# A change to a kernel

A Trainium2 kernel in raw Bass. Each change is traced through the code before it is run; then its result is given, and at the end why.

## The inputs

From the reference program:

~~~python
D_MODEL = 1024
BATCH = 1
SEQ = 256
DEPTH = 2
P_DIM = 256
NORM_EPS = 1e-6
MLA_HEADS = 8
MLA_Q_RANK = 384
MLA_KV_RANK = 256
MLA_NOPE = 64
MLA_ROPE = 32
MLA_V = 64
ROPE_THETA = 10000.0
Q_BLOCK = 128
DIL_CONFIGS = ((128, 1), (512, 4), (2048, 16))
DIL_GROUPS = len(DIL_CONFIGS)
DIL_HEADS_PER_GROUP = 8
DIL_HEADS = DIL_GROUPS * DIL_HEADS_PER_GROUP
DIL_HEAD_DIM = 64
DIL_WIDTH = DIL_HEADS * DIL_HEAD_DIM
D_FF = 3584
N_EXPERTS = 8
TOP_K = 2
D_EXPERT = 3584
N_DENSE_LAYERS = (DEPTH + 1) // 2
N_MOE_LAYERS = DEPTH // 2
IN_WIDTHS = (MLA_Q_RANK, MLA_KV_RANK, MLA_ROPE, DIL_WIDTH, DIL_WIDTH, DIL_WIDTH, D_MODEL, D_MODEL)
D_IN = sum(IN_WIDTHS)
kernel_name = "hybrid_mla_dilated_moe_ple"
_drawn_inputs = setup_inputs
def setup_inputs(seed: int = 0) -> dict:
    key = jax.random.key(seed)
    keys = jax.random.split(key, 32)
    counter = iter(range(32))
    nk = lambda: keys[next(counter)]
    w = lambda shape, fan_in: jax.random.normal(nk(), shape, jnp.float32) * (fan_in ** -0.5)
    gain = lambda shape: 1.0 + 0.05 * jax.random.normal(nk(), shape, jnp.float32)
    start = jax.random.randint(nk(), (BATCH, 1), 0, 1024, dtype=jnp.int32)
    positions = start + jnp.arange(SEQ, dtype=jnp.int32)[None, :]
    return {
        "x": jax.random.normal(nk(), (BATCH, SEQ, D_MODEL), jnp.float32),
        "p": jax.random.normal(nk(), (DEPTH, BATCH, SEQ, P_DIM), jnp.float32),
        "positions": positions,
        "attn_norm": gain((DEPTH, D_MODEL)),
        "w_in": w((DEPTH, D_MODEL, D_IN), D_MODEL),
        "q_norm": gain((DEPTH, MLA_Q_RANK)),
        "w_uq": w((DEPTH, MLA_Q_RANK, MLA_HEADS * (MLA_NOPE + MLA_ROPE)), MLA_Q_RANK),
        "kv_norm": gain((DEPTH, MLA_KV_RANK)),
        "w_ukv": w((DEPTH, MLA_KV_RANK, MLA_HEADS * (MLA_NOPE + MLA_V)), MLA_KV_RANK),
        "w_br_mla": w((DEPTH, MLA_HEADS * MLA_V, D_MODEL), MLA_HEADS * MLA_V),
        "w_br_dil": w((DEPTH, DIL_HEADS_PER_GROUP * DIL_HEAD_DIM, D_MODEL), DIL_HEADS_PER_GROUP * DIL_HEAD_DIM),
        "w_out": w((DEPTH, D_MODEL, D_MODEL), D_MODEL),
        "ffn_norm": gain((DEPTH, D_MODEL)),
        "dense_w_gate": w((N_DENSE_LAYERS, D_MODEL, D_FF), D_MODEL),
        "dense_w_up": w((N_DENSE_LAYERS, D_MODEL, D_FF), D_MODEL),
        "dense_w_down": w((N_DENSE_LAYERS, D_FF, D_MODEL), D_FF),
        "router_w": w((N_MOE_LAYERS, D_MODEL, N_EXPERTS), D_MODEL),
        "router_b": 0.01 * jax.random.normal(nk(), (N_MOE_LAYERS, N_EXPERTS), jnp.float32),
        "moe_w_gate": w((N_MOE_LAYERS, N_EXPERTS, D_MODEL, D_EXPERT), D_MODEL),
        "moe_w_up": w((N_MOE_LAYERS, N_EXPERTS, D_MODEL, D_EXPERT), D_MODEL),
        "moe_w_down": w((N_MOE_LAYERS, N_EXPERTS, D_EXPERT, D_MODEL), D_EXPERT),
        "ple_norm": gain((DEPTH, D_MODEL)),
        "ple_w_gate": w((DEPTH, D_MODEL, D_MODEL), D_MODEL),
        "ple_w_proj": w((DEPTH, P_DIM, D_MODEL), P_DIM),
        "final_norm": gain((D_MODEL,)),
    }
def setup_inputs(seed=0):
    import zlib
    import numpy as np
    out = dict(_drawn_inputs(seed))
    spreads = {}
    factors = {'q_norm': 4.904, 'kv_norm': 3.171, 'router_b': 22.25, 'ple_norm': 3.361}
    for name, (base, spread) in spreads.items():
        noise = np.random.default_rng([zlib.crc32(name.encode()), seed]).standard_normal(out[name].shape)
        drawn = base * np.exp(spread * noise) if base else spread * noise
        out[name] = __import__('jax').numpy.asarray(drawn.astype(out[name].dtype))
    for name, factor in factors.items():
        out[name] = (out[name] * factor).astype(out[name].dtype)
    return out
~~~

## The kernel

This version passes the check below. Parts that the changes do not touch are left out, as marked.

~~~python
from contextlib import ExitStack
import numpy as np
import concourse.bass as bass
from concourse import mybir
F32 = mybir.dt.float32
F32R = mybir.dt.float32r
I32 = mybir.dt.int32
U32 = mybir.dt.uint32
ALU = mybir.AluOpType
ACT = mybir.ActivationFunctionType
AX = mybir.AxisListType
P = 128
D = 1024
S = 256
T = S // P
KD = D // P
CH = 512
# ... lines 18 to 25 left out
NF = FF // CH
NE = 8
# ... lines 28 to 31 left out
UPF = 12
# ... lines 33 to 47 left out
MLA_BATCHES = [(0, 0, 4), (0, 4, 4), (1, 0, 2), (1, 2, 2), (1, 4, 2), (1, 6, 2)]
DIL_BATCHES = [(t, h) for h in range(DH) for t in range(T)]
NB_M = len(MLA_BATCHES)
# ... lines 51 to 64 left out
def trunk_kernel(nc, x, p, positions, attn_norm, q_norm, kv_norm, ffn_norm, router_w, router_b, ple_norm,
                 final_norm, stream, out):
    ctx = ExitStack()
    with ctx:
        ctx.enter_context(nc.allow_non_contiguous_dma(reason="small transposing loads of positions"))
        base = (nc.sbuf_base + 63) // 64 * 64
# ... lines 71 to 73 left out
        def at(name, shape, dtype, offset):
            return nc.alloc_sbuf_tensor_at(name, shape, dtype=dtype, offset=offset)
# ... lines 76 to 88 left out
        xs = sb("xs", [P, T, D])
# ... lines 90 to 95 left out
        ident = sb("ident", [P, P])
        iota = sb("iota", [P, P])
# ... lines 98 to 106 left out
        rx = sb("rx", [P, 9, T])
        rq8 = sb("rq", [P, 2, T])
# ... lines 109 to 119 left out
        Tr = region(20480)
# ... lines 121 to 137 left out
        hnat = at("hnat", [P, T, D], F32, Tr)
# ... lines 139 to 164 left out
        hs_hi = at("hs_hi", [P, KD, P], F32R, Dr + 16384)
        hs_lo = at("hs_lo", [P, KD, P], F32R, Dr + 20480)
        e_sig = at("e_sig", [P, CH], F32, Dr + 24576)
        e_act = at("e_act", [P, CH], F32, Dr + 26624)
        eaT_hi = at("eaT_hi", [P, 4, P], F32R, Dr + 28672)
# ... lines 170 to 175 stand in the diff
        rw = at("rw", [P, KD, NE], F32, rt0)
        rw_hl = at("rw_hl", [P, KD, 2, NE], F32R, rt0 + 256)
        rb = at("rb", [P, NE], F32, rt0 + 768)
        lg = at("lg", [P, T, NE], F32, rt0 + 800)
        mx8 = at("mx8", [P, T, 8], F32, rt0 + 864)
# ... lines 181 to 183 left out
        oh2 = at("oh2", [P, T, NE], F32, rt0 + 1120)
        mask = at("mask", [P, T, NE], F32, rt0 + 1184)
        gts = at("gts", [P, T, NE], F32, rt0 + 1248)
        slot = at("slot", [P, T, NE], F32, rt0 + 1312)
        dv = at("dv", [P, T], F32, rt0 + 1376)
# ... lines 189 to 196 stand in the diff
        psg = at("psg", [P, T, D], F32, Dr)
        pp = (o_mla, o_dil)
        ps = ctx.enter_context(nc.psum_tensor("ps", [P, 8, CH], F32))
        def sem(name):
            return ctx.enter_context(nc.semaphore(name))
        raw_in = [sem(f"raw_in{j}") for j in range(RAW)]
        hi_done = sem("hi_done")
        lo_done = sem("lo_done")
        used = sem("used")
        LO0, US0 = 2 * RAW, RING
# ... lines 207 to 213 stand in the diff
        class Norm:
            def __init__(self, k):
                self.sq = n_sq
                self.hn = n_hn
                self.ms, self.rs, self.k = n_ms, n_rs, k
# ... lines 219 to 257 left out
                                                          ("sig", "t1", "act", "tr", "hi", "lo", "xadd"))
        (r_w, r_log, r_v, r_sg, r_msk, r_rank, r_np, hn_h, hn_l) = (sem("r_" + n) for n in (
            "w", "log", "v", "sg", "msk", "rank", "np", "hnh", "hnl"))
        (e_sigd, e_t1, e_actd, e_tr, e_hi, e_lo, e_sel, e_gath, e_hsh, e_hsl, e_st, e_stev, e_yhi, e_ylo,
# ... lines 262 to 267 stand in the diff
        def pair_blocks(b0, rows=P):
            return ps[0:rows, b0:b0 + 2, :].rearrange("p t (k j) -> p t k j", j=P)
        def od_half(dst, g):
            return dst[:, 2 * g:2 * g + 2, :].rearrange("p k (t j) -> p t k j", t=T)
# ... lines 272 to 285 left out
        def lat_groups(dst):
            ds, banks = [], []
# ... lines 288 to 307 left out
        def _(sp):
            xv = x.rearrange("a (t p) d -> p (a t) d", p=P)
            sp.dma_start(xs[:, :, 0:CH], xv[:, :, 0:CH]).then_inc(x_in, 16)
# ... lines 311 to 314 left out
            sp.dma_start(xs[:, :, CH:D], xv[:, :, CH:D]).then_inc(x1_in, 16)
            sp.dma_start(gain[:, CH:D], attn_norm[0, CH:D].partition_broadcast(P)).then_inc(gain1_in, 16)
            def load(s, src, ds=0):
                sp.wait_ge(lo_done, 2 * s + 2 + ds)
# ... lines 319 to 346 left out
        def _(g):
# ... lines 348 to 356 left out
            def link(ins):
                gl[0] += 1
                ins.then_inc(g_link, 1)
                g.wait_ge(g_link, gl[0])
# ... lines 361 to 363 left out
            def power_attn(i):
                n = layers[i].n1
                link(power(n))
                g.tensor_tensor(rq8[:, i, :], rx[:, n.k, :], eighth[:], ALU.mult).then_inc(n.rs, 1)
            def power_lat(n):
                g.wait_ge(n.ms, n.k + 1)
                g.tensor_tensor(rstd[:], ms[:, 0:4], nhalf[:, 0:4], ALU.pow).then_inc(n.rs, 1)
# ... lines 371 to 377 left out
            g.sem_inc(const_ok, 1)
# ... lines 379 to 390 left out
            g.sem_inc(const_ok, 1)
# ... lines 392 to 397 left out
            def dist_masks():
                g.wait_ge(trig_ok, 1)
                for m in range(DG):
                    link(g.affine_select(out=dist[:, m, :], in_=dist[:, m, :], compare_op=ALU.is_ge, fill=BIG,
                                         base=P, pattern=[[-1, 256]], channel_multiplier=1))
                link(g.affine_select(out=dist[:, 0, :], in_=dist[:, 0, :], compare_op=ALU.is_ge, fill=BIG,
                                     base=0, pattern=[[1, 256]], channel_multiplier=-1))
            def rotate(dst, t, n):
                x1, x2 = dst[:, :, 0:16], dst[:, :, 16:32]
                c = cos[:, t, :].unsqueeze(1).to_broadcast([P, n, 16])
                s = sin[:, t, :].unsqueeze(1).to_broadcast([P, n, 16])
                g.tensor_tensor(rt[:, 0, 0:n, :], x1, c, ALU.mult)
                g.tensor_tensor(rt[:, 1, 0:n, :], x2, s, ALU.mult)
                g.tensor_tensor(rt[:, 2, 0:n, :], x2, c, ALU.mult)
# ... lines 412 to 417 stand in the diff
                    g.wait_ge(y.n1.hn, y.n1.g + 4)
                    load_gain(ffn_norm[i])
                    power_attn(i)
                power_lat(y.nl)
# ... lines 422 to 431 left out
                g.sem_inc(y.rope_q, 1)
                for t in range(T):
                    link(g.tensor_copy(knat[:, t, :, NOPE:HQK], krope[:, t, :].unsqueeze(1).to_broadcast([P, MH, ROPE])))
                g.sem_inc(y.rope_k, 1)
                g.wait_ge(y.nl.hn, y.nl.g + 4)
# ... lines 437 to 444 left out
                if i == 0:
                    link(power(y.n2))
                    g.tensor_tensor(r2[:], rx[:, y.n2.k, :], rx[:, y.n2.k, :], ALU.mult).then_inc(y.n2.rs, 1)
                else:
# ... lines 449 to 454 stand in the diff
            power(nfin).then_inc(nfin.rs, 1)
        @block.scalar
        def _(a):
            cur = [0]
            def split_to(n, dyn=0, de=0, kinds=None):
                while cur[0] < n:
                    u = cur[0]
                    s = u // 2
                    if u == 0:
                        a.wait_ge(raw0_in, 16)
                    else:
                        a.wait_ge(raw_in[s % RAW], 16 * (s // RAW + 1) + de)
                    a.wait_ge(used, dyn + u + 1)
                    src, dst = unit_views(u, raw, hi)
                    a.activation(dst, src, ACT.Copy).then_inc(hi_done, 1)
                    cur[0] += 1
            def square_lat(n):
                for j, (src, spare) in enumerate(lat_pairs()):
                    a.activation(spare, src, ACT.Square, accum_out=ss[:, j:j + 1]).then_inc(n.sq, 1)
            def square(n, h, sem=None, base=0):
                for j in (2 * h, 2 * h + 1):
                    t = groups[j][1]
                    if sem is None:
                        a.wait_ge(n.hn, n.g + j + 1)
                    else:
                        a.wait_ge(sem, base + j + 1)
                    a.activation(junk[:, j, :], xs[:, t, CH * h:CH * h + CH], ACT.Square,
                                 accum_out=ss[:, j:j + 1]).then_inc(n.sq, 1)
            def round_groups(trs, his, dsts, banks, base=0):
                for j, (dst, bank) in enumerate(zip(dsts, banks)):
                    a.wait_ge(trs, base + j + 1)
                    a.activation(dst, bank, ACT.Copy).then_inc(his, 1)
            def hT_round(n, h):
                dsts, banks = hT_groups(hT_hi)
                for j in (2 * h, 2 * h + 1):
                    a.wait_ge(n.tr, n.g + j + 1)
                    a.activation(dsts[j], banks[j], ACT.Copy).then_inc(n.hi, 1)
            def scale_ready(n):
                a.wait_ge(n.rs, n.k + 1)
            def col(n, t):
                return rx[:, n.k, t:t + 1]
            def done(u, dyn=0):
                a.wait_ge(used, dyn + u + 1 + US0)
            def attn(i, dyn=0, de=0):
# ... lines 499 to 510 left out
                for t in range(T):
                    a.activation(lat[:, t, CH:LAT + ROPE], ps[:, t, 0:160], ACT.Copy,
                                 scale=col(y.n1, t)).then_inc(y.ev_act, 1)
# ... lines 514 to 519 left out
                for j in range(3):
# ... lines 521 to 525 left out
                    for t in range(T):
                        a.activation(vd[:, t, CH * j:CH * j + CH], ps[:, 2 * (j % 2) + t, :], ACT.Copy,
                                     scale=col(y.n1, t)).then_inc(y.ev_act, 1)
# ... lines 529 to 549 left out
                def chunk_evac(j):
# ... lines 551 to 554 left out
                    for t in range(T):
                        a.activation(chunk[:, j % 2, t, :], ps[:, bank + t, :], ACT.Copy,
                                     scale=rq8[:, i, t:t + 1] if j < 3 else col(y.n1, t)).then_inc(y.ev_act, 1)
                def exps(n):
# ... lines 559 to 561 left out
                    nh, w = (MLA_BATCHES[n][2], 128 * (MLA_BATCHES[n][0] + 1)) if n < NB_M else (
# ... lines 563 to 582 left out
                def gate_evac(j, func, sig):
                    done(b + U_G + 4 * j + 3)
                    for t in range(T):
                        a.activation(gates[:, j // 2, t, CH * (j % 2):CH * (j % 2) + CH], ps[:, GATE_BANKS[t], :], func,
                                     scale=col(y.n1, t)).then_inc(sig, 1)
# ... lines 588 to 629 left out
                his, banks = hT_groups(hT_hi)
# ... lines 631 to 650 left out
            def ple_gate(i, c, dyn=0):
# ... lines 652 to 654 left out
                for t in range(T):
                    a.activation(psg[:, t, CH * c:CH * c + CH], ps[:, 4 + 2 * c + t, :], ACT.Sigmoid,
                                 scale=col(y.n3, t)).then_inc(y.pev_act, 1)
# ... lines 658 to 663 left out
            def f_sigmoid(u, dyn, n):
                a.wait_ge(used, dyn + u + 1 + US0)
                a.activation(f_sig[:, 0, :], ps[:, 0, :], ACT.Sigmoid, scale=col(layers[0].n2, 0))
                a.activation(f_sig[:, 1, :], ps[:, 1, :], ACT.Sigmoid, scale=col(layers[0].n2, 1)).then_inc(f_sigd, 1)
            def f_round(n):
                a.wait_ge(f_tr, n)
                a.activation(tok_blocks(faT_hi, 4), pair_blocks(6), ACT.Copy).then_inc(f_hi, 1)
# ... lines 671 to 675 left out
            with a.Fori(0, NF - 1) as j:
                ub = b + 8
                dj, dr = j * UPF, j * 16
# ... lines 679 to 709 left out
            n2 = layers[1].n2
            scale_ready(n2)
            for t in range(T):
                a.activation(hn_hi[:, t, :], hnat[:, t, :], ACT.Copy, scale=col(n2, t)).then_inc(hn_h, 1)
# ... lines 714 to 716 left out
            a.activation(w12[:, 1, :], dv[:], ACT.Sigmoid, scale=-1.0).then_inc(r_sg, 1)
            proj_out(1)
            a.wait_ge(r_np, 1)
            npv = a.value_load(npass[0:1, 0:1], min_val=1, max_val=2)
            b = FF0[1]
# ... lines 722 to 736 stand in the diff
                    split_to(ub + 7, dyn, dr)
                    a.wait_ge(e_actd, ch + 1)
                    done(ub + 3, dyn)
# ... lines 740 to 787 stand in the diff
            cur[0] = g0
            split_to(g0 + 3, **kw)
            hT_round(n3, 0)
# ... lines 791 to 800 left out
            for t in range(T):
                m = hnat[:, t, 0:CH]
                a.activation(m, m, ACT.Copy, scale=col(nfin, t)).then_inc(fin_act, 1)
        @block.vector
        def _(v):
            cur = [0]
            vl = [0]
            def link(ins):
                vl[0] += 1
                ins.then_inc(v_link, 1)
                v.wait_ge(v_link, vl[0])
            def split_to(n, dyn=0):
                while cur[0] < n:
                    u = cur[0]
                    v.wait_ge(hi_done, dyn + u + 1)
                    src, h = unit_views(u, raw, hi)
                    _, dst = unit_views(u, raw, lo)
                    v.tensor_tensor(dst, src, h, ALU.subtract).then_inc(lo_done, 1)
                    cur[0] += 1
            def done(u, dyn=0):
                v.wait_ge(used, dyn + u + 1 + US0)
            def lat_norm(n, ngain):
                v.wait_ge(n.sq, n.g + 4)
                v.tensor_scalar(ms[:, 0:2], ss[:, 0:2], 1.0 / QR, EPS, ALU.mult, ALU.add)
                v.tensor_scalar(ms[:, 2:4], ss[:, 2:4], 1.0 / KVR, EPS, ALU.mult, ALU.add).then_inc(n.ms, 1)
                v.wait_ge(n.rs, n.k + 1)
                v.wait_ge(glat_in, ngain)
                for c0, c1, col in ((0, QR, 0), (QR, LAT, 2)):
                    for t in range(T):
                        m = lat[:, t, c0:c1]
                        v.scalar_tensor_tensor(out=m, in0=m, scalar=rstd[:, col + t:col + t + 1], in1=glat[:, c0:c1],
                                               op0=ALU.mult, op1=ALU.mult).then_inc(n.hn, 1)
            def x_gain(n, j):
                h, t = groups[j][0], groups[j][1]
                c = slice(CH * h, CH * h + CH)
                v.tensor_tensor(hnat[:, t, c], xs[:, t, c], gain[:, c], ALU.mult).then_inc(n.hn, 1)
# ... lines 837 to 893 left out
            def attn(i, dyn=0):
# ... lines 895 to 930 left out
                def prep(n):
# ... lines 932 to 935 left out
                    if n < NB_M:
                        t, h0, nh = MLA_BATCHES[n]
# ... lines 938 to 954 left out
                def normalise(n):
                    v.wait_ge(y.pv, n + 1)
                    o = ps[:, 6, :]
                    if n < NB_M:
                        t, h0, nh = MLA_BATCHES[n]
# ... lines 960 to 1162 left out
            n2 = layers[1].n2
            v.wait_ge(n2.rs, n2.k + 1)
            v.wait_ge(hn_h, 1)
            v.scalar_tensor_tensor(out=hn_lo[:, 0, :], in0=hnat[:, 0, :], scalar=col(n2, 0), in1=hn_hi[:, 0, :],
                                   op0=ALU.mult, op1=ALU.subtract).then_inc(hn_l, 1)
# ... lines 1168 to 1179 left out
            v.tensor_tensor(dv[:], mx8[:, :, 0], mx8[:, :, 1], ALU.subtract).then_inc(r_v, 1)
# ... lines 1181 to 1184 left out
            v.tensor_tensor(mask[:], oh1[:], oh2[:], ALU.add).then_inc(r_msk, 1)
# ... lines 1186 to 1191 left out
            link(v.scalar_tensor_tensor(out=slot[:], in0=ps[:, RANK, 0:2 * NE].rearrange("p (t e) -> p t e", e=NE),
                                        scalar=1.0, in1=mask[:], op0=ALU.add, op1=ALU.mult))
            v.tensor_scalar(slot[:], slot[:], -1.0, None, ALU.add)
            link(v.tensor_reduce(tot[:], ps[:, RANK, 2 * NE:3 * NE], AX.X, ALU.max))
            v.tensor_scalar(npass[:], tot[0:1, :], float(P), 1.0, ALU.is_gt, ALU.add).then_inc(r_np, 1)
# ... lines 1197 to 1203 stand in the diff
                                   op0=ALU.mult, op1=ALU.subtract).then_inc(hn_l, 1)
            v.wait_ge(r_np, 1)
            npv = v.value_load(npass[0:1, 0:1], min_val=1, max_val=2)
# ... lines 1207 to 1225 stand in the diff
                def up(ch, u, dyn):
# ... lines 1227 to 1237 stand in the diff
                                    ALU.subtract).then_inc(e_lo, 1)
# ... lines 1239 to 1297 stand in the diff
            dyn = (npv - 1) * (UPE * NE)
# ... lines 1299 to 1305 stand in the diff
            hT_rest(n3, 0)
            split_to(g0 + 3, dyn)
# ... lines 1308 to 1313 stand in the diff
            mean_square(nfin)
            v.wait_ge(nfin.rs, nfin.k + 1)
            for t in range(T):
                m = hnat[:, t, CH:D]
                v.tensor_scalar(m, m, col(nfin, t), None, ALU.mult).then_inc(fin_vec, 1)
        @block.tensor
        def _(pe):
# ... lines 1321 to 1344 left out
            def turn_tiles(src, trs, ready, base, which=(0, 1, 2, 3)):
                for j in which:
                    h, t = groups[j]
                    pe.wait_ge(ready, base + j + 1)
# ... lines 1349 to 1353 left out
            def attn(i, dyn=0):
# ... lines 1355 to 1413 left out
                def scores(n):
# ... lines 1415 to 1419 left out
                    if n < NB_M:
                        t, h0, nh = MLA_BATCHES[n]
# ... lines 1422 to 1447 left out
                def values(n):
# ... lines 1449 to 1451 left out
                    if n < NB_M:
                        t, h0, nh = MLA_BATCHES[n]
# ... lines 1454 to 1574 left out
            n2 = layers[0].n2
# ... lines 1576 to 1617 left out
            n2 = layers[1].n2
            pe.wait_ge(layers[1].plo, 1)
            pe.wait_ge(n2.lo, n2.g + 2)
# ... lines 1621 to 1624 left out
            for h in range(2):
                pe.wait_ge(n2.lo, n2.g + 2 * h + 2)
# ... lines 1627 to 1639 left out
            pe.matmul(ps[:, RANK, 2 * NE:3 * NE], ones[:], mask[:, 0, :], start=True, stop=False)
            pe.matmul(ps[:, RANK, 2 * NE:3 * NE], ones[:], mask[:, 1, :], start=False, stop=True).then_inc(r_rank, 1)
            pe.wait_ge(r_np, 1)
            npv = pe.value_load(npass[0:1, 0:1], min_val=1, max_val=2)
# ... lines 1644 to 1651 stand in the diff
                            pe.wait_ge(layers[1].pout, 4)
                        for k in range(KD):
                            for t in range(T):
                                ins = pe.matmul(ps[:, banks[k // 4], P * (k % 4):P * (k % 4) + P],
                                                src[:, t, P * k:P * k + P], sel[:, t, :], start=(t == 0), stop=(t == T - 1))
                    ins.then_inc(e_gath, 1)
                def turn(ch):
                    pe.wait_ge(e_actd, ch + 1)
                    for k in range(4):
                        ins = pe.transpose(ps[:, 6, P * k:P * k + P], e_act[:, P * k:P * k + P], ident[:])
                    ins.then_inc(e_tr, 1)
# ... lines 1663 to 1711 stand in the diff
                    unit(b + m, dq, hs_hi, hs_lo, (2, CH), 2 * m, (0,), 0, m == 0, m == 3)
# ... lines 1713 to 1739 stand in the diff
                        ins = pe.matmul(o, st, y_lo[:, CH * c:CH * c + CH], start=False, stop=True)
                    ins.then_inc(e_scat, 1)
            dyn = (npv - 1) * (UPE * NE)
            n3, g0 = layers[1].n3, PLG0[1]
            turn_tiles(hnat, n3.tr, e_hn, npv * 2, (0, 1))
# ... lines 1745 to 1749 left out
def weight_stream(w):
    stream = np.zeros((N_SLABS, P, SLAB), np.float32)
    at = [0]
# ... lines 1753 to 1783 left out
    def ffn(experts, before_last_down=None):
        steps = [(e, f) for e in experts for f in range(NF)]
# ... lines 1786 to 1824 left out
~~~

## The check

Each version is built for the chip and then run in the instruction-level simulator with its race detector on. The run must end, and the outputs must be finite and agree with the reference within bounds. A version can fail by a data race, a semaphore race, a deadlock, NaN or inf, wrong values, a read of memory that it has not written, or a refusal by the build. The simulator fills memory that was never written with NaN and refuses most reads of bytes that still belong to an earlier tile.

## Change 1, to the kernel above

~~~diff
--- before.py
+++ after.py
@@ -170,6 +170,11 @@
         eaT_lo = at("eaT_lo", [P, 4, P], F32R, Dr + 30720)
         y_hi = at("y_hi", [P, D], F32R, Dr + 32768)
         y_lo = at("y_lo", [P, D], F32R, Dr + 36864)
+        hnf = at("hnf", [P, T, D], F32, Tr + 8192)
+        hsn = at("hsn", [P, D], F32, Tr + 16384)
+        ysb = at("ysb", [P, D], F32, Tr)
+        hbuf = nc.dram_tensor("hbuf", (S + P, D), F32, kind="Internal").ap()
+        ybuf = nc.dram_tensor("ybuf", (S + P, D), F32, kind="Internal").ap()
         sel = at("sel", [P, T, P], F32R, Dr + 40960)
         selT = at("selT", [P, S], F32R, Dr + 41984)
         rt0 = Dr + 43008
@@ -189,8 +194,15 @@
         w12 = at("w12", [P, 2, T], F32, rt0 + 1408)
         tot = at("tot", [P, 1], F32, rt0 + 1440)
         npass = at("npass", [1, 1], I32, rt0 + 1472)
-        gcol = at("gcol", [P, T], F32, rt0 + 1504)
-        gslot = at("gslot", [P, 1], F32, rt0 + 1536)
+        gtok = at("gtok", [P, T, 2], F32, rt0 + 1504)
+        gcur = at("gcur", [P, 1], F32, rt0 + 1536)
+        toki = at("toki", [P, T], I32, rt0 + 1568)
+        dump = at("dump", [P, 1], F32, rt0 + 1600)
+        meta = at("meta", [P, 2], F32, rt0 + 1632)
+        found = at("found", [P, 2], F32, rt0 + 1760)
+        spare = at("spare", [P, 1], F32, rt0 + 1664)
+        idx_in = at("idx_in", [P, 1], U32, rt0 + 1696)
+        idx_out = at("idx_out", [P, 1], U32, rt0 + 1728)
         pnat = at("pnat", [P, T, PD], F32, Dr + 49152)
         peT_hi = at("peT_hi", [P, 2, S], F32R, Dr + 51200)
         peT_lo = at("peT_lo", [P, 2, S], F32R, Dr + 53248)
@@ -207,7 +219,7 @@
         x_in, x1_in, pos_in, const_ok = sem("x_in"), sem("x1_in"), sem("pos_in"), sem("const_ok")
         gain0_in, gain1_in, raw0_in = sem("gain0_in"), sem("gain1_in"), sem("raw0_in")
         gain_in, glat_in, p_in, rw_in = sem("gain_in"), sem("glat_in"), sem("p_in"), sem("rw_in")
-        v_link, g_link = sem("v_link"), sem("g_link")
+        v_link, g_link, g_past = sem("v_link"), sem("g_link"), sem("g_past")
         ang_ok, trig_ok, rot_ok = sem("ang_ok"), sem("trig_ok"), sem("rot_ok")
         n_sq, n_ms, n_rs, n_hn = sem("n_sq"), sem("n_ms"), sem("n_rs"), sem("n_hn")
         n_tr, n_hi, n_lo = sem("n_tr"), sem("n_hi"), sem("n_lo")
@@ -262,6 +274,10 @@
          e_scat, e_xadd, e_hn) = (sem("e_" + n) for n in (
              "sig", "t1", "act", "tr", "hi", "lo", "sel", "gath", "hsh", "hsl", "st", "stev", "yhi", "ylo",
              "scat", "xadd", "hn"))
+        hy_in, rows_in, rows_out, x_back, x_kept = (sem(n) for n in (
+            "hy_in", "rows_in", "rows_out", "x_back", "x_kept"))
+        e_tok, e_step, e_meta, e_found, e_gate, e_ht, e_nh, e_nl, e_y = (sem("e_" + n) for n in (
+            "tok", "step", "meta", "found", "gate", "ht", "nh", "nl", "y"))
         out_done, fin_act, fin_vec = sem("out_done"), sem("fin_act"), sem("fin_vec")
         def tok_blocks(dst, n):
             return dst[:, 0:n, :].rearrange("p k (t j) -> p t k j", t=T)
@@ -412,6 +428,58 @@
                 link(g.tensor_tensor(rt[:, 3, 0:n, :], x1, s, ALU.mult))
                 g.tensor_tensor(x1, rt[:, 0, 0:n, :], rt[:, 1, 0:n, :], ALU.subtract)
                 link(g.tensor_tensor(x2, rt[:, 2, 0:n, :], rt[:, 3, 0:n, :], ALU.add))
+            def rows_of(buf):
+                return buf[0:S, :].rearrange("(t p) d -> p t d", p=P)
+            def expert_rows(n2):
+                g.wait_ge(n2.rs, n2.k + 1)
+                g.dma_start(rows_of(ybuf), xs[:]).then_inc(hy_in, 16)
+                g.dma_start(ybuf[S:S + P, :], xs[:, 0, :]).then_inc(hy_in, 16)
+                for t in range(T):
+                    link(g.tensor_scalar(hnf[:, t, :], hnat[:, t, :], rx[:, n2.k, t:t + 1], None, ALU.mult))
+                g.dma_start(rows_of(hbuf), hnf[:]).then_inc(hy_in, 16)
+                g.dma_start(hbuf[S:S + P, :], hnf[:, 0, :]).then_inc(hy_in, 16)
+                link(g.iota(toki[:], [[P, T]], base=1, channel_multiplier=1))
+                link(g.tensor_copy(gtok[:, :, 1], toki[:]))
+                link(g.tensor_scalar(dump[:], gtok[:, 0, 1:2], float(S), None, ALU.add))
+                g.sem_inc(e_tok, 1)
+                g.wait_ge(hy_in, 64)
+                g.wait_ge(r_np, 1)
+                npv = g.value_load(npass[0:1, 0:1], min_val=1, max_val=2)
+                steps = [0]
+                with g.Fori(0, npv) as q:
+                    def past(sem, n):
+                        g.wait_ge(sem, n)
+                        g.sem_inc(g_past, 1)
+                    def turn(ins):
+                        steps[0] += 1
+                        ins.then_inc(e_step, 1)
+                        past(e_step, q * (6 * NE) + steps[0])
+                    def slots(n):
+                        past(e_found, q * NE + (n + 1))
+                        turn(g.tensor_copy(meta[:], found[:]))
+                        turn(g.tensor_scalar(spare[:], meta[:, 1:2], 0.0, None, ALU.is_equal))
+                        turn(g.tensor_tensor(spare[:], spare[:], dump[:], ALU.mult))
+                        turn(g.tensor_tensor(spare[:], spare[:], meta[:, 1:2], ALU.add))
+                        turn(g.tensor_scalar(idx_in[:], spare[:], -1.0, None, ALU.add))
+                    def take(n):
+                        turn(g.tensor_copy(idx_out[:], idx_in[:]))
+                        g.tensor_copy(gcur[:], meta[:, 0:1]).then_inc(e_gate, 1)
+                        past(e_gate, q * NE + (n + 1))
+                    slots(0)
+                    take(0)
+                    for e in range(NE - 1):
+                        slots(e + 1)
+                        g.indirect_dma_start(hsn[:], None, hbuf[:], bass.IndirectOffsetOnAxis(idx_in[:, 0:1], 0)).then_inc(rows_in, 16)
+                        past(e_y, q * (2 * NE - 2) + (2 * e + 2))
+                        g.indirect_dma_start(ybuf[:], bass.IndirectOffsetOnAxis(idx_out[:, 0:1], 0), ysb[:], None,
+                                             compute_op=ALU.add).then_inc(rows_out, 16)
+                        past(rows_out, q * (16 * NE - 16) + (16 * e + 16))
+                        take(e + 1)
+                    g.dma_start(xs[:], rows_of(ybuf)).then_inc(x_back, 16)
+                    past(e_xadd, q * 2 + 4)
+                    g.dma_start(rows_of(ybuf), xs[:]).then_inc(x_kept, 16)
+                    past(x_kept, q * 16 + 16)
+                    assert steps[0] == 6 * NE
             for i in range(2):
                 y = layers[i]
                 if i:
@@ -449,6 +517,8 @@
                     power(y.n2).then_inc(y.n2.rs, 1)
                 g.wait_ge(y.n2.hn, y.n2.g + 4)
                 load_gain(ple_norm[i])
+                if i == 1:
+                    expert_rows(y.n2)
                 g.wait_ge(y.n3.hn, y.n3.g + 4)
                 load_gain(attn_norm[1] if i == 0 else final_norm)
                 power(y.n3).then_inc(y.n3.rs, 1)
@@ -722,15 +792,20 @@
             with a.Fori(0, npv) as q:
                 dq = q * (UPE * NE)
                 rq = q * (16 * 7 * NE)
-                def gather_round(ex):
-                    a.wait_ge(e_gath, ex + 1)
+                def gather_round():
+                    a.wait_ge(e_gath, q + 1)
                     a.activation(hs_hi[:], ps[:, 6:8, :].rearrange("p b (k s) -> p (b k) s", s=P),
                                  ACT.Copy).then_inc(e_hsh, 1)
-                def step(ub, dyn, dr, ch, ex, first=False, sel_t=False, ysc=(), gath=None):
+                def rows_round(halves):
+                    for h in range(2):
+                        a.wait_ge(e_ht, halves + h + 1)
+                        a.activation(hs_hi[:, 4 * h:4 * h + 4, :], ps[:, 6 + h, :].rearrange("p (k s) -> p k s", s=P),
+                                     ACT.Copy).then_inc(e_nh, 1)
+                def step(ub, dyn, dr, ch, sel_t=False, metas=None, ysc=(), ex=None, halves=None):
                     cur[0] = ub
                     if 1 in ysc:
                         split_to(ub + 3, dyn, dr)
-                        y_round(1, ub - 1, dyn, ex)
+                        y_out(1, ub - 1, dyn, ex)
                     split_to(ub + 5, dyn, dr)
                     a.wait_ge(e_tr, ch)
                     a.activation(eaT_hi[:], ps[:, 6, :].rearrange("p (k s) -> p k s", s=P), ACT.Copy).then_inc(e_hi, 1)
@@ -740,48 +815,55 @@
                     a.activation(e_sig[:], ps[:, 0, :], ACT.Sigmoid).then_inc(e_sigd, 1)
                     split_to(ub + 10, dyn, dr)
                     if sel_t:
-                        a.wait_ge(e_st, ex + 1)
-                        a.activation(selT[:], ps[:, 7, 0:S], ACT.Copy)
-                        a.activation(gslot[:], ps[:, 7, S:S + 1], ACT.Copy).then_inc(e_stev, 1)
+                        a.wait_ge(e_st, q + 1)
+                        a.activation(selT[:], ps[:, 7, 0:S], ACT.Copy).then_inc(e_stev, 1)
+                    if metas is not None:
+                        a.wait_ge(e_meta, metas)
+                        a.activation(found[:], ps[:, 7, 0:2], ACT.Copy).then_inc(e_found, 1)
                     if 0 in ysc:
-                        y_round(0, ub + 5, dyn, ex)
+                        y_out(0, ub + 5, dyn, ex)
                     split_to(ub + 12, dyn, dr)
-                    if gath is not None:
-                        gather_round(gath)
-                def y_round(c, u, dyn, ex):
+                    if halves is not None:
+                        rows_round(halves)
+                def y_out(c, u, dyn, ex):
                     done(u, dyn)
-                    a.wait_ge(e_stev, ex + 1)
-                    a.activation(y_hi[:, CH * c:CH * c + CH], ps[:, 4 + c, :], ACT.Copy, scale=gslot[:, 0:1]).then_inc(e_yhi, 1)
+                    a.wait_ge(e_gate, ex + 1)
+                    a.activation(ysb[:, CH * c:CH * c + CH], ps[:, 4 + c, :], ACT.Copy, scale=gcur[:, 0:1]).then_inc(e_y, 1)
+                def y_round(c, u, dyn):
+                    done(u, dyn)
+                    a.wait_ge(e_gate, q * NE + NE)
+                    a.activation(y_hi[:, CH * c:CH * c + CH], ps[:, 4 + c, :], ACT.Copy, scale=gcur[:, 0:1]).then_inc(e_yhi, 1)
                 cur[0] = b
                 split_to(b + 3, dq, rq)
-                gather_round(q * NE)
+                gather_round()
                 split_to(b + 7, dq, rq)
                 done(b + 3, dq)
                 a.wait_ge(e_actd, q * (NF * NE) + 1)
                 a.activation(e_sig[:], ps[:, 0, :], ACT.Sigmoid).then_inc(e_sigd, 1)
                 split_to(b + 8, dq, rq)
-                step(b + 8, dq, rq, q * (NF * NE) + 1, q * NE)
+                step(b + 8, dq, rq, q * (NF * NE) + 1, metas=q * NE + 1)
+                a.wait_ge(e_gate, q * NE + 1)
                 with a.Fori(0, NE - 1) as e:
                     dyn = e * UPE + dq
                     dr = e * 112 + rq
                     ch0 = q * (NF * NE) + e * NF
                     ex = q * NE + e
                     for f in range(2, NF):
-                        step(b + 20 + 12 * (f - 2), dyn, dr, ch0 + f, ex, sel_t=(f == 2),
-                             gath=(ex + 1) if f == NF - 1 else None)
-                    step(b + 80, dyn, dr, ch0 + NF, ex, ysc=(0,))
-                    step(b + 92, dyn, dr, ch0 + NF + 1, ex, ysc=(1,))
+                        step(b + 20 + 12 * (f - 2), dyn, dr, ch0 + f, metas=(q * NE + e + 2) if f == 3 else None,
+                             halves=(q * (2 * NE - 2) + 2 * e) if f == NF - 1 else None)
+                    step(b + 80, dyn, dr, ch0 + NF, ysc=(0,), ex=ex)
+                    step(b + 92, dyn, dr, ch0 + NF + 1, ysc=(1,), ex=ex)
                 bl = b + UPE * (NE - 1)
                 el = NE - 1
                 for f in range(2, NF):
-                    step(bl + 20 + 12 * (f - 2), dq, rq, q * (NF * NE) + (el * NF + f), q * NE + el, sel_t=(f == 2))
+                    step(bl + 20 + 12 * (f - 2), dq, rq, q * (NF * NE) + (el * NF + f), sel_t=(f == 2))
                 cur[0] = bl + 80
                 split_to(bl + 81, dq, rq)
                 a.wait_ge(e_tr, q * (NF * NE) + NE * NF)
                 a.activation(eaT_hi[:], ps[:, 6, :].rearrange("p (k s) -> p k s", s=P), ACT.Copy).then_inc(e_hi, 1)
                 split_to(bl + 84, dq, rq)
-                y_round(0, bl + 81, dq, q * NE + el)
-                y_round(1, bl + 83, dq, q * NE + el)
+                y_round(0, bl + 81, dq)
+                y_round(1, bl + 83, dq)
             dyn, de = (npv - 1) * (UPE * NE), (npv - 1) * (16 * 7 * NE)
             n3, g0 = layers[1].n3, PLG0[1]
             kw = dict(dyn=dyn, de=de)
@@ -1197,7 +1279,7 @@
             def build(e):
                 for t in range(T):
                     v.tensor_scalar(sel[:, t, :], iota[:], slot[:, t, bass.ds(e, 1)], None, ALU.is_equal)
-                v.tensor_copy(gcol[:].unsqueeze(2), gts[:, :, bass.ds(e, 1)]).then_inc(e_sel, 1)
+                v.tensor_copy(gtok[:, :, 0:1], gts[:, :, bass.ds(e, 1)]).then_inc(e_sel, 1)
             build(0)
             v.wait_ge(hn_h, 2)
             v.scalar_tensor_tensor(out=hn_lo[:, 1, :], in0=hnat[:, 1, :], scalar=col(n2, 1), in1=hn_hi[:, 1, :],
@@ -1207,19 +1289,19 @@
             b = FF0[1]
             with v.Fori(0, npv) as q:
                 dq = q * (UPE * NE)
-                def gather_copy(ex):
-                    v.wait_ge(e_gath, ex + 1)
+                def gather_copy():
+                    v.wait_ge(e_gath, q + 1)
                     v.tensor_copy(hs_lo[:].rearrange("p (b k) s -> p b k s", b=2),
                                   ps[:, 2:4, :].rearrange("p b (k s) -> p b k s", s=P)).then_inc(e_hsl, 1)
-                def y_rest(c, ex):
-                    v.wait_ge(e_yhi, ex * 2 + (c + 1))
-                    v.scalar_tensor_tensor(out=y_lo[:, CH * c:CH * c + CH], in0=ps[:, 4 + c, :], scalar=gslot[:, 0:1],
+                def rows_rest(halves):
+                    for h in range(2):
+                        v.wait_ge(e_nh, halves + h + 1)
+                        v.tensor_tensor(hs_lo[:, 4 * h:4 * h + 4, :], ps[:, 6 + h, :].rearrange("p (k s) -> p k s", s=P),
+                                        hs_hi[:, 4 * h:4 * h + 4, :], ALU.subtract).then_inc(e_nl, 1)
+                def y_rest(c):
+                    v.wait_ge(e_yhi, q * 2 + (c + 1))
+                    v.scalar_tensor_tensor(out=y_lo[:, CH * c:CH * c + CH], in0=ps[:, 4 + c, :], scalar=gcur[:, 0:1],
                                            in1=y_hi[:, CH * c:CH * c + CH], op0=ALU.mult, op1=ALU.subtract).then_inc(e_ylo, 1)
-                def x_add(ex):
-                    v.wait_ge(e_scat, ex + q + 1)
-                    for t, banks in ((0, ps[:, 2:4, :]), (1, ps[:, 6:8, :])):
-                        m = xs[:, t, :].rearrange("p (c n) -> p c n", c=2)
-                        v.tensor_tensor(m, m, banks, ALU.add).then_inc(e_xadd, 1)
                 def gate_up(ch):
                     v.wait_ge(e_sigd, ch + 1)
                     v.tensor_tensor(e_sig[:], e_sig[:], ps[:, 0, :], ALU.mult).then_inc(e_t1, 1)
@@ -1227,11 +1309,8 @@
                     done(u, dyn)
                     v.wait_ge(e_t1, ch + 2)
                     v.tensor_tensor(e_act[:], e_sig[:], ps[:, 1, :], ALU.mult).then_inc(e_actd, 1)
-                def step(ub, dyn, ch, ex, ysc=(), scat=False, sel_next=None, gath=None):
+                def step(ub, dyn, ch, sel_next=None, metas=None, halves=None):
                     cur[0] = ub
-                    if 1 in ysc:
-                        split_to(ub + 3, dyn)
-                        y_rest(1, ex)
                     split_to(ub + 5, dyn)
                     v.wait_ge(e_hi, ch)
                     v.tensor_tensor(eaT_lo[:], ps[:, 6, :].rearrange("p (k s) -> p k s", s=P), eaT_hi[:],
@@ -1239,59 +1318,55 @@
                     split_to(ub + 8, dyn)
                     gate_up(ch)
                     split_to(ub + 10, dyn)
-                    if 0 in ysc:
-                        y_rest(0, ex)
-                    if scat:
-                        x_add(ex)
                     if sel_next is not None:
-                        v.wait_ge(e_st, ex + 1)
+                        v.wait_ge(e_meta, metas)
                         build(sel_next)
                     split_to(ub + 12, dyn)
                     up(ch, ub + 9, dyn)
-                    if gath is not None:
-                        gather_copy(gath)
+                    if halves is not None:
+                        rows_rest(halves)
                 cur[0] = b
                 split_to(b + 3, dq)
-                gather_copy(q * NE)
+                gather_copy()
                 split_to(b + 8, dq)
                 ch = q * (NF * NE)
                 gate_up(ch)
                 up(ch, b + 7, dq)
-                step(b + 8, dq, ch + 1, q * NE)
+                step(b + 8, dq, ch + 1)
                 with v.Fori(0, NE - 1) as e:
                     dyn = e * UPE + dq
                     ch0 = q * (NF * NE) + e * NF
-                    ex = q * NE + e
                     for f in range(2, NF):
-                        step(b + 20 + 12 * (f - 2), dyn, ch0 + f, ex, sel_next=(e + 1) if f == 4 else None,
-                             gath=(ex + 1) if f == NF - 1 else None)
-                    step(b + 80, dyn, ch0 + NF, ex, ysc=(0,))
-                    step(b + 92, dyn, ch0 + NF + 1, ex, ysc=(1,), scat=True)
+                        step(b + 20 + 12 * (f - 2), dyn, ch0 + f, sel_next=(e + 1) if f == 2 else None,
+                             metas=q * NE + e + 1, halves=(q * (2 * NE - 2) + 2 * e) if f == NF - 1 else None)
+                    step(b + 80, dyn, ch0 + NF)
+                    step(b + 92, dyn, ch0 + NF + 1)
                 bl = b + UPE * (NE - 1)
                 el = NE - 1
                 for f in range(2, NF):
-                    step(bl + 20 + 12 * (f - 2), dq, q * (NF * NE) + (el * NF + f), q * NE + el)
+                    step(bl + 20 + 12 * (f - 2), dq, q * (NF * NE) + (el * NF + f))
                 cur[0] = bl + 80
                 split_to(bl + 81, dq)
                 v.wait_ge(e_hi, q * (NF * NE) + NE * NF)
                 v.tensor_tensor(eaT_lo[:], ps[:, 6, :].rearrange("p (k s) -> p k s", s=P), eaT_hi[:],
                                 ALU.subtract).then_inc(e_lo, 1)
                 split_to(bl + 83, dq)
-                v.wait_ge(e_st, q * NE + NE)
+                v.wait_ge(e_st, q + 1)
                 v.tensor_scalar(slot[:], slot[:], -float(P), None, ALU.add).then_inc(r_msk, 1)
                 v.wait_ge(r_msk, q + 2)
                 build(0)
                 split_to(bl + 84, dq)
-                y_rest(0, q * NE + el)
-                y_rest(1, q * NE + el)
+                y_rest(0)
+                y_rest(1)
+                v.wait_ge(x_back, q * 16 + 16)
                 for c in range(2):
-                    v.wait_ge(e_scat, q * (NE + 1) + (NE + c))
+                    v.wait_ge(e_scat, q * 2 + (c + 1))
                     for t in range(T):
                         m = xs[:, t, CH * c:CH * c + CH]
                         ins = v.tensor_tensor(m, m, ps[:, 2 + 4 * t + c, :], ALU.add)
                     ins.then_inc(e_xadd, 1)
                     if c == 0:
-                        v.wait_ge(e_xadd, q * (2 * NE) + (2 * NE + 1))
+                        v.wait_ge(e_xadd, q * 2 + 3)
                         gain_ready(layers[1].n3)
                         for t in range(T):
                             v.tensor_tensor(hnat[:, t, 0:CH], xs[:, t, 0:CH], gain[:, 0:CH], ALU.mult).then_inc(e_hn, 1)
@@ -1299,7 +1374,7 @@
             n3, g0 = layers[1].n3, PLG0[1]
             cur[0] = g0
             v.sem_inc(n3.hn, 2)
-            v.wait_ge(e_xadd, npv * (2 * NE) + 2)
+            v.wait_ge(e_xadd, npv * 2 + 2)
             for j in range(2, 4):
                 x_gain(n3, j)
             split_to(g0 + 1, dyn)
@@ -1308,6 +1383,7 @@
             hT_rest(n3, 1)
             mean_square(n3)
             split_to(g0 + 7, dyn)
+            v.wait_ge(x_kept, npv * 16)
             ple_gate(1, 0, nfin)
             split_to(g0 + 8, dyn)
             ple_gate(1, 1, nfin)
@@ -1644,8 +1720,8 @@
             b = FF0[1]
             with pe.Fori(0, npv) as q:
                 dq = q * (UPE * NE)
-                def gather(ex):
-                    pe.wait_ge(e_sel, ex + 1)
+                def gather():
+                    pe.wait_ge(e_sel, q * NE + 1)
                     for src, banks in ((hn_hi, (6, 7)), (hn_lo, (2, 3))):
                         if src is hn_lo:
                             pe.wait_ge(hn_l, 2)
@@ -1663,49 +1739,51 @@
                 def down(u, dyn, c, first, last):
                     for m in range(2):
                         unit(u + m, dyn, eaT_hi, eaT_lo, (2, CH), 2 * m, (4 + c,), 0, first and m == 0, last and m == 1)
-                def scatter(ex):
-                    pe.wait_ge(e_ylo, ex * 2 + 4)
-                    for t, banks in ((0, (2, 3)), (1, (6, 7))):
-                        for c in range(2):
-                            pe.matmul(ps[:, banks[c], :], selT[:, P * t:P * t + P], y_hi[:, CH * c:CH * c + CH], start=True, stop=False)
-                            ins = pe.matmul(ps[:, banks[c], :], selT[:, P * t:P * t + P], y_lo[:, CH * c:CH * c + CH], start=False, stop=True)
-                    ins.then_inc(e_scat, 1)
-                def step(ub, dyn, ch, ex, fd, scat=False, sel_t=False, gath=None, new=None):
-                    if new is not None:
-                        pe.wait_ge(e_hsl, new + 1)
-                        pe.wait_ge(e_hsh, new + 1)
+                def slot_rows(n):
+                    pe.wait_ge(e_tok, 1)
+                    pe.wait_ge(e_sel, n)
+                    for t in range(T):
+                        ins = pe.matmul(ps[:, 7, 0:2], sel[:, t, :].bitcast(F32), gtok[:, t, :],
+                                        start=(t == 0), stop=(t == T - 1))
+                    ins.then_inc(e_meta, 1)
+                def rows_turn(n):
+                    pe.wait_ge(rows_in, n)
+                    for h in range(2):
+                        for k in range(4):
+                            ins = pe.transpose(ps[:, 6 + h, P * k:P * k + P], hsn[:, P * (4 * h + k):P * (4 * h + k) + P], ident[:])
+                        ins.then_inc(e_ht, 1)
+                def step(ub, dyn, ch, fd, free=None, sel_t=False, metas=None, rows=None, halves=None):
+                    if halves is not None:
+                        pe.wait_ge(e_nl, halves + 1)
                     pe.wait_ge(e_t1, ch + 1)
                     unit(ub, dyn, hs_hi, hs_lo, (2, CH), 0, (0,), 0, True, False)
                     unit(ub + 1, dyn, hs_hi, hs_lo, (2, CH), 2, (0,), 0, False, False)
-                    if sel_t:
-                        pe.wait_ge(e_xadd, ex * 2 + 2)
                     turn(ch)
+                    if halves is not None:
+                        pe.wait_ge(e_nl, halves + 2)
                     unit(ub + 2, dyn, hs_hi, hs_lo, (2, CH), 4, (0,), 0, False, False)
                     unit(ub + 3, dyn, hs_hi, hs_lo, (2, CH), 6, (0,), 0, False, True)
                     pe.wait_ge(e_lo, ch)
-                    if fd == 0:
-                        pe.wait_ge(e_ylo, ex * 2 + (4 if scat else 2))
+                    if free is not None:
+                        pe.wait_ge(free[0], free[1] + 1)
                     down(ub + 4, dyn, 0, fd == 0, fd == NF - 1)
                     if sel_t:
                         for t in range(T):
-                            pe.transpose(ps[:, 7, P * t:P * t + P], sel[:, t, :].bitcast(F32), ident[:])
-                        for t in range(T):
-                            ins = pe.matmul(ps[:, 7, S:S + 1], sel[:, t, :].bitcast(F32), gcol[:, t:t + 1],
-                                            start=(t == 0), stop=(t == T - 1))
+                            ins = pe.transpose(ps[:, 7, P * t:P * t + P], sel[:, t, :].bitcast(F32), ident[:])
                         ins.then_inc(e_st, 1)
-                    if scat:
-                        scatter(ex)
+                    if metas is not None:
+                        slot_rows(metas)
                     for m in range(4):
                         unit(ub + 6 + m, dyn, hs_hi, hs_lo, (2, CH), 2 * m, (1,), 0, m == 0, m == 3)
-                    if gath is not None:
-                        pe.wait_ge(e_stev, ex + 1)
-                        gather(gath)
+                    if rows is not None:
+                        rows_turn(rows)
+                    if free is not None:
+                        pe.wait_ge(free[0], free[1] + 2)
                     down(ub + 10, dyn, 1, fd == 0, fd == NF - 1)
-                ex0 = q * NE
-                pe.wait_ge(e_xadd, ex0 * 2 + 2)
-                gather(ex0)
-                pe.wait_ge(e_hsl, ex0 + 1)
-                pe.wait_ge(e_hsh, ex0 + 1)
+                pe.wait_ge(e_xadd, q * 2 + 2)
+                gather()
+                pe.wait_ge(e_hsl, q + 1)
+                pe.wait_ge(e_hsh, q + 1)
                 ch = q * (NF * NE)
                 pe.wait_ge(e_t1, ch + 1)
                 for m in range(4):
@@ -1713,27 +1791,27 @@
                 pe.wait_ge(e_actd, ch + 1)
                 for m in range(4):
                     unit(b + 4 + m, dq, hs_hi, hs_lo, (2, CH), 2 * m, (1,), 0, m == 0, m == 3)
-                step(b + 8, dq, ch + 1, ex0, 0)
+                step(b + 8, dq, ch + 1, 0, free=(e_ylo, q * 2), metas=q * NE + 1)
                 with pe.Fori(0, NE - 1) as e:
                     dyn = e * UPE + dq
                     ch0 = q * (NF * NE) + e * NF
-                    ex = q * NE + e
+                    halves = q * (2 * NE - 2) + 2 * e
                     for f in range(2, NF):
-                        step(b + 20 + 12 * (f - 2), dyn, ch0 + f, ex, f - 1, sel_t=(f == 2),
-                             gath=(ex + 1) if f == NF - 1 else None)
-                    step(b + 80, dyn, ch0 + NF, ex, NF - 1, new=ex + 1)
-                    step(b + 92, dyn, ch0 + NF + 1, ex, 0, scat=True)
+                        step(b + 20 + 12 * (f - 2), dyn, ch0 + f, f - 1, metas=(q * NE + e + 2) if f == 3 else None,
+                             rows=(q * (16 * NE - 16) + 16 * e + 16) if f == NF - 1 else None)
+                    step(b + 80, dyn, ch0 + NF, NF - 1, halves=halves)
+                    step(b + 92, dyn, ch0 + NF + 1, 0, free=(e_y, halves))
                 bl = b + UPE * (NE - 1)
                 el = NE - 1
                 for f in range(2, NF):
-                    step(bl + 20 + 12 * (f - 2), dq, q * (NF * NE) + (el * NF + f), q * NE + el, f - 1, sel_t=(f == 2))
+                    step(bl + 20 + 12 * (f - 2), dq, q * (NF * NE) + (el * NF + f), f - 1, sel_t=(f == 2))
                 chl = q * (NF * NE) + NE * NF
                 turn(chl)
                 pe.wait_ge(e_lo, chl)
                 down(bl + 80, dq, 0, False, True)
                 down(bl + 82, dq, 1, False, True)
                 for c in range(2):
-                    pe.wait_ge(e_ylo, (q * NE + el) * 2 + (3 + c))
+                    pe.wait_ge(e_ylo, q * 2 + (3 + c))
                     for t in range(T):
                         o, st = ps[:, 2 + 4 * t + c, :], selT[:, P * t:P * t + P]
                         pe.matmul(o, st, y_hi[:, CH * c:CH * c + CH], start=True, stop=False)
~~~

### Trace

1. Hunks in order.
- Allocations: `hnf` Tr+8192..16384, `hsn` Tr+16384..20480, `ysb` Tr..4096 (over `hnat`), DRAM `hbuf` and `ybuf` of 384 rows.
- Small tiles: `gtok`, `gcur`, `toki`, `dump`, `meta`, `found`, `spare`, `idx_in`, `idx_out` at rt0+1504..1768.
- Semaphores: `g_past`, five DMA ones, nine `e_` ones.
- GpSimd: `expert_rows`, called for i == 1 after `load_gain(ple_norm[i])`.
- Scalar: one `gather_round` per pass, `rows_round` from banks 6/7, `found` from bank 7, `y_out` into `ysb`.
- Vector: `build` fills `gtok` column 0; `rows_rest`; per-expert `x_add` gone; waits on `x_back` and `x_kept`.
- Tensor: `slot_rows` (bank 7), `rows_turn` (banks 6/7), `free` waits on banks 4/5; per-expert scatter gone.

2. Space. Tr has 20480 bytes, and `hsn` ends exactly there. rt0 is Dr+43008, so `found` ends at Dr+44776, below `pnat` at Dr+49152. The new small offsets do not overlap: `gtok` takes 16 bytes at 1504, `meta` 8 at 1632, `found` 8 at 1760. Other names in Tr are left out.

3. Is `hnat` still needed when `ysb` is written? Scalar and Vector read it for `hn_hi`/`hn_lo`, and GpSimd for `hnf`. `y_out` does `a.wait_ge(e_gate, ex + 1)`, and `e_gate` follows the linked `hnf` writes. The hn reads precede `gather`, hence all expert work. At the pass end Vector writes `hnat` only after `x_back`, which GpSimd issues after the last `rows_out` wait. The overlap is ordered both ways.

4. Indices. `toki` is base 1, step 128 over t, plus p: token+1. `sel.T @ gtok` gives [slot, (gate, token+1)], summed over t by `start=(t == 0)`. An empty slot has meta[:,1] = 0, so spare = dump = p+1+256 and the index is 256+p, at most 383, inside 384 rows. A filled slot gives the token. Within one scatter all 128 indices differ, as the Trainium skill's DMA page requires for accumulate-add. Rows 256 to 383 of both buffers are initialised, and an empty slot's gate is 0, so dump rows stay finite.

5. Startup DMAs: four add 16 each to `hy_in`, and `g.wait_ge(hy_in, 64)` takes the whole total. `xs` is final by then, since `n2.rs` follows its squares. `hnf` writes are linked before their DMA.

6. GpSimd counts. `slots` makes 5 `turn`s and `take` 1: 6 x 8 = 48 per pass, matching `q * (6 * NE)`. `e_gate` gains 8 per pass; `rows_in` and `rows_out` 7 x 16 = 112 = 16*NE-16; `e_y` 14 = 2*NE-2. With q=1, e=0 the scatter wait is 14+2 = 16, met by the first two `y_out`s of pass 1.

7. Meta counts. Tensor calls `slot_rows(q*NE+1)` at b+8, then q*NE+e+2 at f==3 for e=0..6: 8 per pass. `build(0)` supplies `e_sel` 1; `build(e+1)` at f==2 supplies e+2, one step before its use. Its wait `e_meta >= q*NE+e+1` protects `sel` and `gtok` from the previous reader. The tail `build(0)` makes 9, as q=1 needs, after `e_st`.

8. Could `found` be overwritten before GpSimd copies it? Between numbers 0 and 1, Scalar executes `a.wait_ge(e_gate, q * NE + 1)`. Later, number n's copy precedes its gather; Tensor's `rows_in` wait, then `e_ht`, precede Scalar's next write. The same chain protects `idx_in` and `hsn`: `slots(e+2)` waits for an `e_found` that is behind `rows_turn` of e+1.

9. `idx_out` and `gcur` change only in `take(e+1)`, after the wait on `rows_out`. `ysb` is refilled only after the following `e_gate`, so the scatter DMA has landed. Two accumulates are never in flight together, since each full completion is awaited.

10. hs tiles. `rows_turn` sits after units ub+6..9 of f=6, the last readers of the old `hs_hi`/`hs_lo`. Matmuls complete in program order, by the TensorE page, so `e_ht` implies those reads ended. The remaining down units read only `eaT`. At b+80 Tensor takes halves+1 before k 0..3 and halves+2 before k 4..7. The layout `hs_hi[:, 4h+k, :]` from column block 4h+k matches the gather. Rounded high part and subtracted rest reproduce the fp32 row.

11. PSUM collisions. Bank 6 in f=6: `e_lo` for ch is taken before `rows_turn`, so the readers of the old transposes are done; the next `turn` follows `e_nl` halves+1. Bank 7: `found` is read before `rows_in` can exist, and the next `slot_rows` follows `e_nl` halves+2. Scalar reading bank 7 while Vector reads bank 6 uses different banks. The last expert's `selT` read precedes the tail matmuls through `y_round` -> `e_yhi` -> `e_ylo`, which replaces the dropped `e_stev` wait.

12. Banks 4/5. At b+92 `down` c=0 waits `e_y` halves+1, produced in Scalar's b+80 step; c=1 waits halves+2, produced at the head of b+92 after `done(b+91)`. At b+8 the wait is `e_ylo` q*2+1 and +2. The old tail wait of (q*NE+el)*2+4 = 18 with 16 increments implies two initial credits, so pass 0 goes through; pass 1 needs 3 and 4 and pass 0 leaves 4.

13. Is there a cycle? Scalar waits `e_gate` e+1 at b+80; `take(e)` needs `e_y` of expert e-1 only. `slots(e+1)` needs `found` at f==3, and Tensor needs the gathered rows at f==6. The last scatter waits for `e_y` 14, issued in e=6, then `take(7)` frees `y_round`. Scalar's `e_found` stage follows split ub+10, a position the removed `sel_t` stage also held. No loop closes.

14. xs hand-over. `x_back` is issued after every `rows_out`, and Vector waits for it. `e_xadd` starts at 2 by the gather's old first wait; two per pass give 3 and 4, matching `q * 2 + 3`, `past(e_xadd, q * 2 + 4)` and `npv * 2 + 2`. `x_kept` is awaited by GpSimd before the next pass and by Vector before `ple_gate`. Inside the pass, Vector's `hnat` reads of `xs` come before its second `e_xadd`.

15. `gtok`: Vector writes column 0 while GpSimd may write column 1, unordered. The bytes are disjoint, and `slot_rows` takes `e_tok` and `e_sel` before reading, so nothing is shared. GpSimd operands are all SBUF, the accumulating and indirect DMAs are on its own queue, and the PSUM reads stay on Scalar and Vector.

16. Gain and tail. `load_gain(ple_norm[1])` runs before `expert_rows`, so `gain_ready` in the pass cannot wait on GpSimd's loop. The next `load_gain` still waits for `n3.hn`.

17. Weighing. No printed line leaves a failure. The riskiest new access is the scatter-add from `ysb` over old `hnat`, closed by `past(rows_out, ...)` ahead of `take(e + 1)`. Residual doubt is the unseen Tr tenants beneath `hnf` and `hsn`, and how finely interleaved `gtok` writes are judged. The forecast is a pass.

Verdict before the run: it passes the check (chance of passing: 73 in 100).

### Result

The version passed the check.

## Why change 1 passed

A near version failed with a data race:

~~~text
RaceCondition: Single-core race (core 0)
WRITE(meta_157) without proper synchronization with prior op READ(meta_157) which is Pool instruction #142, but this WRITE is only synchronized with Pool instructions through #141.
Prior Instruction I-729 :  PL TensorCopy wait:S[g_link]>=60 out=[dt.float32@gcur_154_set:[[1, 128], [1, 1]]] in=[dt.float32@meta_157_set:[[2, 128], [1, 1]]]  update:S[e_gate]++1
Current Instruction I-733 :  PL TensorCopy wait:S[e_found]>=R[Pool_tmp_730] out=[dt.float32@meta_157_set:[[2, 128], [1, 2]]] in=[dt.float32@found_158_set:[[2, 128], [1, 2]]]  update:S[g_link]++1
~~~

From that version to this one (the hunks that bear on the fault; 3 others are left out):

~~~diff
--- before.py
+++ after.py
@@ -446,15 +446,24 @@
                 g.wait_ge(r_np, 1)
                 npv = g.value_load(npass[0:1, 0:1], min_val=1, max_val=2)
+                steps = [0]
                 with g.Fori(0, npv) as q:
+                    def past(sem, n):
+                        g.wait_ge(sem, n)
+                        g.sem_inc(g_past, 1)
+                    def turn(ins):
+                        steps[0] += 1
+                        ins.then_inc(e_step, 1)
+                        past(e_step, q * (6 * NE) + steps[0])
                     def slots(n):
-                        g.wait_ge(e_found, q * NE + (n + 1))
-                        link(g.tensor_copy(meta[:], found[:]))
-                        link(g.tensor_scalar(spare[:], meta[:, 1:2], 0.0, None, ALU.is_equal))
-                        link(g.tensor_tensor(spare[:], spare[:], dump[:], ALU.mult))
-                        link(g.tensor_tensor(spare[:], spare[:], meta[:, 1:2], ALU.add))
-                        link(g.tensor_scalar(idx_in[:], spare[:], -1.0, None, ALU.add))
+                        past(e_found, q * NE + (n + 1))
+                        turn(g.tensor_copy(meta[:], found[:]))
+                        turn(g.tensor_scalar(spare[:], meta[:, 1:2], 0.0, None, ALU.is_equal))
+                        turn(g.tensor_tensor(spare[:], spare[:], dump[:], ALU.mult))
+                        turn(g.tensor_tensor(spare[:], spare[:], meta[:, 1:2], ALU.add))
+                        turn(g.tensor_scalar(idx_in[:], spare[:], -1.0, None, ALU.add))
                     def take(n):
-                        link(g.tensor_copy(idx_out[:], idx_in[:]))
+                        turn(g.tensor_copy(idx_out[:], idx_in[:]))
                         g.tensor_copy(gcur[:], meta[:, 0:1]).then_inc(e_gate, 1)
+                        past(e_gate, q * NE + (n + 1))
                     slots(0)
                     take(0)
~~~

The place where the near version broke is the reuse of `meta`. `take(n)` reads it last, in `g.tensor_copy(gcur[:], meta[:, 0:1]).then_inc(e_gate, 1)`, and the next `slots` overwrites it with `turn(g.tensor_copy(meta[:], found[:]))`.

In this version `past(e_gate, q * NE + (n + 1))` follows that read, so Pool waits for the read to finish before the write can issue.

The near version lacked that wait. Its message names the pair: I-729 reads `meta` into `gcur` and increments `e_gate`; I-733 writes `meta` after waiting only on `e_found`. The write is ordered through instruction #141 only, and the read is #142.

The expert is not printed. In the code printed here `take(0)` is also covered through Scalar's `a.wait_ge(e_gate, q * NE + 1)`, which precedes `e_found` 2. Likely the pair is `take(1)` against `slots(2)`: by `e_found` 3 Scalar has waited only for `e_gate` 1.

The deciding rule comes from the message: Pool program order alone does not order the two. The Trainium skill's GPSIMD page has each core finish its share before its next instruction. Both copies cover the same 128 partitions from start 0, so this pair would likely do no harm on a chip (not run).

`turn` also replaces static `link` counts, which a second pass would find already met (not run).

The trace in hindsight. The forecast was right. Steps 8 and 9 decided most of it, following `found`, `idx_in`, `hsn`, `idx_out` and `gcur` round the loop. Neither tests `meta`, whose reader in `take` must end before the next `slots`; that is where the near version failed.

Step 13 is false twice. "needs e_y of expert e-1 only": `take(e)` also stands behind `slots(e)`, which waits for `e_found` q*NE+e+1. "the removed sel_t stage": that stage remains and runs for the last expert at f==2. Step 9's "only in `take(e+1)`" omits `take(0)`, which also writes `idx_out` and `gcur`; in a second pass it stands behind the `x_kept` wait of the first.

Steps 2 and 16 rested on left-out lines, the other Tr tenants and `gain_ready`. The pass settles, for this simulated run, the doubts about Tr and about the interleaved columns of `gtok`.

To carry over. When a scratch tile is refilled on each trip of a GpSimd loop, find its last reader on that same engine and check that a wait that covers that reader, or an explicit drain, comes before the refill. Inside a dynamic loop, check that the waited count for work repeated on each trip grows with the loop index.
